# A change to a kernel

A Trainium2 kernel in raw Bass. Each change is traced through the code before it is run; then its result is given, and at the end why.

## The inputs

From the reference program:

~~~python
D_MODEL = 1024
BATCH = 1
SEQ = 512
DEPTH = 2
N_A = (DEPTH + 1) // 2
N_B = DEPTH - N_A
GLA_HEADS = 4
QK_DIM = D_MODEL // 2
V_DIM = D_MODEL
DK = QK_DIM // GLA_HEADS
DV = V_DIM // GLA_HEADS
GATE_RANK = 16
GATE_NORMALIZER = 16.0
CHUNK = 64
A_IN_DIM = 2 * QK_DIM + V_DIM + GATE_RANK + V_DIM
SB_HEADS = 16
SB_HEAD_DIM = D_MODEL // SB_HEADS
SB_DIM = SB_HEADS * SB_HEAD_DIM
Q_BLOCK = 128
N_GROUPS = 4
EXPERTS_PER_GROUP = 4
N_EXPERTS = N_GROUPS * EXPERTS_PER_GROUP
TOP_K = 2
D_EXPERT = D_MODEL // 2
RMS_EPS = 1e-6
kernel_name = "yoco_gla_stickbreaking_hmoe"
_drawn_inputs = setup_inputs
def setup_inputs(seed: int = 0) -> dict:
    key = jax.random.key(seed)
    ks = iter(jax.random.split(key, 32))
    f32 = jnp.float32
    def nrm(shape, scale):
        return jax.random.normal(next(ks), shape, f32) * scale
    def gain(shape):
        return 1.0 + 0.01 * jax.random.normal(next(ks), shape, f32)
    D = D_MODEL
    return {
        "x": jax.random.normal(next(ks), (BATCH, SEQ, D), f32),
        "a_norm": gain((N_A, D)),
        "a_w_in": nrm((N_A, D, A_IN_DIM), D ** -0.5),
        "a_w_gk2": nrm((N_A, GATE_RANK, QK_DIM), GATE_RANK ** -0.5),
        "a_b_gk2": nrm((N_A, QK_DIM), 0.01),
        "a_o_norm": gain((N_A, DV)),
        "a_w_out": nrm((N_A, V_DIM, D), V_DIM ** -0.5),
        "kv_norm": gain((D,)),
        "w_kv": nrm((D, 2 * SB_DIM), D ** -0.5),
        "b_norm": gain((N_B, D)),
        "b_w_q": nrm((N_B, D, SB_DIM), D ** -0.5),
        "b_w_out": nrm((N_B, SB_DIM, D), SB_DIM ** -0.5),
        "m_norm": gain((DEPTH, D)),
        "m_w_group": nrm((DEPTH, D, N_GROUPS), D ** -0.5),
        "m_b_group": nrm((DEPTH, N_GROUPS), 0.01),
        "m_w_expert": nrm((DEPTH, D, N_EXPERTS), D ** -0.5),
        "m_b_expert": nrm((DEPTH, N_EXPERTS), 0.01),
        "m_w_gate": nrm((DEPTH, N_EXPERTS, D, D_EXPERT), D ** -0.5),
        "m_w_up": nrm((DEPTH, N_EXPERTS, D, D_EXPERT), D ** -0.5),
        "m_w_down": nrm((DEPTH, N_EXPERTS, D_EXPERT, D), D_EXPERT ** -0.5),
        "final_norm": gain((D,)),
    }
def setup_inputs(seed=0):
    import zlib
    import numpy as np
    out = dict(_drawn_inputs(seed))
    spreads = {}
    factors = {'a_b_gk2': 3.748,
     'kv_norm': 4.57,
     'b_norm': 7.94,
     'm_b_group': 2.79,
     'm_b_expert': 3.998,
     'final_norm': 5.898}
    for name, (base, spread) in spreads.items():
        noise = np.random.default_rng([zlib.crc32(name.encode()), seed]).standard_normal(out[name].shape)
        drawn = base * np.exp(spread * noise) if base else spread * noise
        out[name] = __import__('jax').numpy.asarray(drawn.astype(out[name].dtype))
    for name, factor in factors.items():
        out[name] = (out[name] * factor).astype(out[name].dtype)
    return out
~~~

## The kernel

This version passes the check below. Parts that the changes do not touch are left out, as marked.

~~~python
from contextlib import ExitStack
import concourse.bass as bass
import numpy as np
from concourse import mybir
F32 = mybir.dt.float32
F32R = mybir.dt.float32r
BF16 = mybir.dt.bfloat16
I32 = mybir.dt.int32
U32 = mybir.dt.uint32
ALU = mybir.AluOpType
ACT = mybir.ActivationFunctionType
AX = mybir.AxisListType
P = 128
D = 1024
T = 512
NT = T // P
KT = D // P
EPS = 1e-6
LAYERS = 2
GH, DK, DV, RANK, CHUNK = 4, 128, 256, 16, 64
# ... lines 21 to 24 left out
NCH = T // CHUNK
# ... lines 26 to 30 left out
ZC = 5 * T // 2
# ... lines 32 to 45 left out
BK = 4
BN = 512
BW = BK * BN
RAW, PAIR_SLOTS = 4, 6
SPLIT = 2
A_BLOCKS = 16
E_BLOCKS = 6
L_BLOCKS = A_BLOCKS + NE * E_BLOCKS
# ... lines 54 to 58 left out
        for ins in instructions:
# ... lines 60 to 62 left out
def trunk(nc, x, a_norm, a_w_in, a_w_gk2, a_b_gk2, a_o_norm, a_w_out, kv_norm, w_kv, b_norm, b_w_q,
          b_w_out, m_norm, m_w_group, m_b_group, m_w_expert, m_b_expert, m_w_gate, m_w_up, m_w_down,
          final_norm, out):
    with ExitStack() as ctx:
# ... lines 67 to 70 left out
        rows = nc.dram_tensor("normed_rows", [T, D], F32).ap()
        row_quarters = rows.rearrange("t (q c) -> (t q) c", q=4)
        table = nc.dram_tensor("output_table", [ROWS, D], F32).ap()
        h = sb("h", [P, NT, D])
        with nc.sbuf_tensor("xn_r", [P, NT * D], F32R) as xn_r:
            pass
        xn = sb("xn", [P, NT, D])
        with nc.sbuf_tensor("xT_f", [P, 4, BW], F32) as xT_f:
            pass
        xT_hi = sb("xT_hi", [P, KT, T], F32R)
        xT_lo = sb("xT_lo", [P, KT, T], F32R)
        raw = sb("raw", [P, RAW, BW])
        with nc.sbuf_tensor("w_f", [P, 4, BW], F32) as w_f:
# ... lines 84 to 86 left out
        with nc.sbuf_tensor("s_f", [P, 2 * ZC], F32) as s_f:
# ... lines 88 to 91 left out
        gain = sb("gain", [P, D])
        with nc.sbuf_tensor("pad_r", [P, 14336 + DV], F32R) as pad_r:
            pass
        with nc.sbuf_tensor("pad_b", [P, 2 * (14336 + DV)], BF16) as pad_b:
            pass
        pad = sb("pad", [P, 14336 + DV])
# ... lines 98 to 101 left out
        before = sb("before", [P, P], BF16)
# ... lines 103 to 113 left out
        rstd = sb("rstd", [P, 16])
        decay = sb("decay", [P, GH, NCH])
# ... lines 116 to 125 left out
        raw_slots = [raw[:, s, :] for s in range(RAW)]
        hi_slots, lo_slots = ([w[:, s, :] for s in range(SPLIT)] for w in (w_hi, w_lo))
        pair_slots = [t[:, 2 * n:2 * n + 2, :] for t in (raw, w_f, xT_f) for n in range(2)]
        pair_slots.append(xn[:, :, :].rearrange("p (b i) n -> p b (i n)", b=2))
        for layer in range(LAYERS):
# ... lines 131 to 135 left out
        gate = region(6144, 2048).rearrange("p (h t) -> p h t", h=GH)
        lrT = pad[0:RANK, 4096:4096 + T]
        wgk2 = pad[0:RANK, 4096 + T:4096 + 2 * T]
        v = region(8192, 4096).rearrange("p (i n) -> p i n", i=NT)
# ... lines 140 to 146 stand in the diff
        rawf = raw[:, 0:2, :].rearrange("p s n -> p (s n)")
        wt = rawf[:, 0:5 * T]
        zt = [rawf[:, 5 * T:7 * T], rawf[:, 7 * T:8 * T], gain[:, :]]
        zt_first = xn[:, 0, :]
# ... lines 151 to 153 left out
        xg = pad[0:CAP, 3072:3072 + D]
        sil2, hid2, y2 = region(4096, 3 * P), region(4608, 3 * P), region(5120, 6 * P)
        xe = [s_f[:, ZC * n:ZC * n + KT * CAP].rearrange("p (k c) -> p k c", k=KT) for n in range(2)]
        he = [s_f[:, n:n + BK * CAP].rearrange("p (k c) -> p k c", k=BK) for n in (ZC + KT * CAP, KT * CAP)]
        sil = pad[0:CAP, 4096:4096 + F]
        hid = pad[0:CAP, 4608:4608 + F]
        y_sb = pad[0:CAP, 8192:8192 + D]
# ... lines 161 to 163 left out
        y_rows = [xn[:, i, :] for i in range(NT)] + [region(D * i, D) for i in range(NT)]
# ... lines 165 to 200 left out
        hT = [region(9216 + D * n, D) for n in range(2)]
# ... lines 202 to 208 left out
        ps = ctx.enter_context(nc.psum_tensor("ps", [P, 8, 512], F32))
# ... lines 210 to 215 left out
        A = sems("gains_loaded small_loaded hi_done act_chain ssq_done rs_first xT_hi_done panel_out lr_hi_done first_hi bc_out "
                 "gate_ln gate_exp ktok_out half_squared o_squared xn_scaled router_exp z_exp z_ln "
                 "weights_done oT_hi_done hT_out router_loaded rows_stored")
        V = sems("lo_done first_lo dve_chain gains_out qk_out lr_ready ms_ready diag_ready xn_ready xT_lo_done h_half gates_in "
                 "gate_abs gate_cum q_dec k_inv gate_toend k_toend att_out state_done og_ready r_ready hT_half "
                 "group_diff second_diff sel_ready places_ready tokens_ready quads_ready pos_ready last_list combined rstd_ready z_abs L_done L_lo_done oT_lo_done")
        M = sems("gains_tr bc_done blk_used xT_tr lr_done gates_done ktok_tr att_done upd_done inter_done out_half hT_tr logits_done "
# ... lines 223 to 238 left out
        ve, se, te, ge = nc.vector, nc.scalar, nc.tensor, nc.gpsimd
# ... lines 240 to 254 left out
        def pair_of(layer, p, g=0):
# ... lines 256 to 262 left out
        def used_before_split(c):
# ... lines 264 to 266 left out
            same = [L_BLOCKS * l + m for l in range(layer + 1) for m in range(A_BLOCKS) if L_BLOCKS * l + m < c]
# ... lines 268 to 275 left out
        streams = [[panel(a_w_in[0], c, k0) for c in a_cols for k0 in halves]
                   + [panel(a_w_out[0], c, k0) for c in (0, BN) for k0 in halves],
                   [panel(w_kv, c, k0) for c in (D, D + BN, 0, BN) for k0 in halves]
                   + [panel(b_w_q[0], c, k0) for c in (0, BN) for k0 in halves]
                   + [panel(b_w_out[0], c, k0) for c in (0, BN) for k0 in halves]]
        def expert_block(layer, kind, e, half):
            w = {"g": m_w_gate, "u": m_w_up, "d": m_w_down}[kind][layer]
            w = w[bass.ds(e, 1), :, :].rearrange("o k n -> (o k) n")
            if kind == "d":
                return w.rearrange("(p h b) n -> p h (b n)", h=2, b=2)[:, half:half + 1, :]
            return w.rearrange("(p h b) n -> p h (b n)", h=2, b=BK)[:, half:half + 1, :]
        def blocks_of(layer):
            return layer * L_BLOCKS + A_BLOCKS
        LOOPS = (NE - 4) // STEPS
# ... lines 290 to 297 stand in the diff
            return t.rearrange("p (g c) -> p g c", g=GROUPS)
        def out_halves(layer, j, half):
            at = 2 * half + j if layer == 0 and j < 2 else 2 * j + half
            return 2 * (NT - 1) * layer + at + 1
        def panel_banks(p):
            return slice(4 * (p % 2), 4 * (p % 2) + 4)
# ... lines 304 to 306 left out
        def block_of(part, r, i):
            first = {0: T * r, 1: T * r, 2: 2 * P * r, 3: T * r + 3 * P}[i]
            return slice(first, first + ZW[i])
# ... lines 310 to 317 left out
        def o_of(i):
            return psf[:, 2048 + 1024 * (i % 2):3072 + 1024 * (i % 2)]
# ... lines 320 to 322 left out
        def last_banks(layer, i):
            first = D * i if layer else D * min(i, 1)
            return psf[:, first:first + D]
        XT = [0, NT, None, 2 * NT]
        def tile_banks(turn, i):
            first = D * (i % 2) + (0 if turn == 1 else 2048)
            return psf[:, first:first + D]
# ... lines 330 to 345 left out
        def _(sp):
            def load(src, c):
                layer, n = divmod(c, L_BLOCKS)
                if n >= RAW:
                    sp.wait_ge(V["lo_done"], splits(c - RAW))
                elif layer:
                    sp.wait_ge(M["blk_used"], L_BLOCKS - 10 + 2 * (n // 2 + 1))
                sp.dma_start(raw_slots[raw_slot(c)].rearrange("p (k n) -> p k n", n=src.shape[2]), src).then_inc(raw_of(c)[0], 16)
            def load_pair(layer, p, blocks, g=0):
                B = blocks_of(layer)
                if p == OWN:
                    sp.wait_ge(A["rows_stored"], 16 * NT * (layer + 1))
                elif p > OWN:
                    sp.wait_ge(M["blk_used"], number(B + 2 * (p - PAIR_SLOTS - (p == OWN + 1)) + 2, g))
                elif p < 2:
                    sp.wait_ge(V["lo_done"], splits(B - 3 + 2 * p))
                else:
                    sp.wait_ge(M["blk_used"], B - 2 if p < 4 else B)
                for n, src in enumerate(blocks):
                    sp.dma_start(pair_slots[slot_of(p)][:, n, :].rearrange("p (k n) -> p k n", n=src.shape[2]),
                                 src).then_inc(pair_of(layer, p)[0], 16)
            def load_up(layer, p, e, half, g=0):
                load_pair(layer, p, [expert_block(layer, kind, e, half) for kind in "gu"], g)
            def load_down(layer, p, e, g=0):
                load_pair(layer, p, [expert_block(layer, "d", e, half) for half in (0, 1)], g)
            for i in range(NT):
                sp.dma_start(h[:, i, :], x[0, i * P:(i + 1) * P, :]).then_inc(x_loaded[i], 16)
# ... lines 373 to 375 left out
            with nc.allow_non_contiguous_dma(reason="512 gate biases and 16 columns a row"):
                for dst, src in ((lr_raw[:, :, :], a_w_in[0, :, GK0:GK0 + RANK].rearrange("(k p) r -> p k r", p=P)),
                                 (wgk2, a_w_gk2[0]), (bgk[:, :], a_b_gk2[0].rearrange("(h p) -> p h", p=P)),
                                 (onorm, a_o_norm[0].partition_broadcast(P))):
                    sp.dma_start(dst, src).then_inc(A["small_loaded"], 16)
            for layer in range(LAYERS):
# ... lines 382 to 389 stand in the diff
                B = blocks_of(layer)
                if layer:
                    sp.wait_ge(M["av_done"], PAIRS)
                for half in (0, 1):
                    load_up(layer, half, 0, half)
                def step(e, k, g=0):
# ... lines 396 to 398 left out
                    if isinstance(e, int) and e == 1:
                        sp.wait_ge(E["x_loaded0"], x_loads(layer, 0, -1))
# ... lines 401 to 403 left out
                with sp.Fori(0, LOOPS) as g:
# ... lines 405 to 408 left out
            for i in range(NT):
                if i == 2:
                    sp.wait_ge(A["xn_scaled"], LAYERS + 1)
                else:
                    sp.wait_ge(V["xn_ready"], NT * LAYERS + (1, 3, None, 4)[i])
                sp.dma_start(out[0, i * P:(i + 1) * P, :], xn[:, i, :]).then_inc(out_stored, 16)
            sp.wait_ge(out_stored, 16 * NT)
        @block.scalar
        def _(act):
            def split(c):
                act.wait_ge(*raw_of(c))
                if used_before_split(c):
                    act.wait_ge(M["blk_used"], used_before_split(c))
                hi, raw_block = hi_slots[split_slot(c)], raw_slots[raw_slot(c)]
                if gain_of(c) is None:
                    se.copy(hi, raw_block).then_inc(A["hi_done"], 1)
                    return
                for kk in range(BK):
                    n, cols = KT * gain_of(c) + BK * (c % 2) + kk, slice(BN * kk, BN * (kk + 1))
                    ins = se.activation(hi[:, cols], raw_block[:, cols], ACT.Copy, scale=gainT[:, n:n + 1])
                    if c == 0 and kk < BK - 1:
                        ins.then_inc(A["first_hi"], 1)
                ins.then_inc(A["hi_done"], 1)
            def load_small(pairs, done):
                with nc.allow_non_contiguous_dma(reason="512 gate biases and 20 router columns a row"):
                    for dst, src in pairs:
                        act.dma_start(dst, src).then_inc(done, 16)
# ... lines 436 to 451 left out
            def out_tiles(layer):
                def squares(j, first, last, n):
                    act.wait_ge(V["h_half"], h_halves(layer, j, last // BN - 1))
                    se.activation(xn[:, j, first:last], h[:, j, first:last], ACT.Square,
                                  accum_out=ss[:, n:n + 1]).then_inc(A["half_squared"], 1)
                def hT_out(j, width):
# ... lines 458 to 460 left out
                    se.copy(hT[j % 2][:, 0:width], psf[:, 0:width]).then_inc(A["hT_out"], 1)
                def rows_out(j):
                    act.dma_start(rows[j * P:(j + 1) * P, :], xn[:, j, :]).then_inc(A["rows_stored"], 16)
                for j in range(NT - 1):
                    squares(j, 0, D, j)
                    rsqrt_first(j, j + 1)
                    hT_out(j, D)
# ... lines 468 to 472 left out
                squares(j, BN, D, j + 1)
# ... lines 474 to 476 left out
                se.activation(xn[:, j, :], xn[:, j, :], ACT.Copy, scale=rstd[:, j:NT]).then_inc(A["xn_scaled"], 1)
# ... lines 478 to 483 left out
            def squares_of(event, i):
                wait_h(act, event, i)
                junk = {0: xn[:, i, :], 2: y_rows[2 * i], 4: region(4096 + D * i, D)}[event]
                se.activation(junk, h[:, i, :], ACT.Square, accum_out=ss[:, i:i + 1]).then_inc(A["ssq_done"], 1)
# ... lines 488 to 491 left out
            def tile_hi(turn, i):
                act.wait_ge(M["xT_tr"], XT[turn] + i + 1)
                se.copy(tile_of(xT_hi, i), tile_banks(turn, i).rearrange("p (k t) -> p k t", k=KT)).then_inc(A["xT_hi_done"], 1)
# ... lines 495 to 497 left out
            def panel_out_tokens(p, last_block, dst, func=ACT.Copy):
                act.wait_ge(M["blk_used"], last_block + 1)
                for i in range(NT):
                    ins = se.activation(dst[:, i, :], ps[:, 4 * (p % 2) + i, :], func, scale=rstd[:, i:i + 1])
# ... lines 502 to 508 left out
            act.wait_ge(V["lr_ready"], 1)
            se.copy(lr_hi, lr_raw[:, :, :]).then_inc(A["lr_hi_done"], 1)
# ... lines 511 to 529 left out
            act.wait_ge(V["gate_toend"], 1)
            se.activation(gate, gate, ACT.Exp, scale=1.0 / GATE_NORM).then_inc(A["gate_exp"], 1)
            for n in range(6, 10):
                split(n)
# ... lines 534 to 540 stand in the diff
            se.preload_act_table_set(LN_EXP)
            act.wait_ge(M["ktok_tr"], 1)
            se.copy(gate[:, 0:2, :], ps[:, 0:2, :]).then_inc(A["ktok_out"], 1)
            split(13)
            def o_squares(i):
# ... lines 546 to 557 stand in the diff
            o_squares(0)
            o_squares(1)
            o_first(0)
            o_squares(2)
            o_first(1)
            tile_hi(1, 0)
            o_squares(3)
# ... lines 565 to 574 stand in the diff
                    se.copy(xg_hi[:, 4 * f:4 * f + 4, :],
                            ps[:, 4 + f, 0:4 * CAP].rearrange("p (k c) -> p k c", k=4)).then_inc(S["x_hi"], 1)
            def silu(S, i, reuse=True):
                if reuse:
                    act.wait_ge(S["mul"], i)
                se.activation(sil, ps[0:CAP, 0, :], ACT.Silu).then_inc(S["silu"], 1)
            def h_hi(S, i, out):
                act.wait_ge(S["h_tr"], i + 1)
                se.copy(out, ps[:, 6, 0:BK * CAP].rearrange("p (k c) -> p k c", k=BK)).then_inc(S["h_hi"], 1)
            def silu_of_parts(i, used, g=0, reuse=True):
                act.wait_ge(M["blk_used"], number(used, g))
# ... lines 586 to 589 left out
            def y_out_of_parts(i, used, g=0, stored=None):
                act.wait_ge(M["blk_used"], number(used, g))
                if stored is not None:
                    act.wait_ge(E["y_stored"], 16 * Y_STORES * stored)
                se.copy(y2, psf[:, 1024:1024 + D - 2 * P]).then_inc(E["y_out"], 1)
            def y_out(S, i):
                se.copy(y_sb, psf[0:CAP, 1024:2048]).then_inc(S["y_out"], 1)
            def experts(layer):
# ... lines 598 to 610 left out
                def tile(j):
# ... lines 612 to 614 left out
                    for b, (kind, half) in enumerate((k, f) for k in "gud" for f in (0, 1)):
                        if b:
                            act.wait_ge(W["lo"], 6 * j + b)
                        src = expert_block(layer, kind, e, half)
                        act.dma_start(over_raw.rearrange("p (k n) -> p k n", n=src.shape[2]),
                                      src).then_inc(W["loaded"], 16)
# ... lines 621 to 623 left out
                        se.copy(hi_slots[b % SPLIT], over_raw).then_inc(W["hi"], 1)
# ... lines 625 to 633 left out
                act.wait_ge(M["blk_used"], B + NE * E_BLOCKS)
# ... lines 635 to 665 left out
            def oT_hi(q):
                act.wait_ge(M["av_done"], q + 1)
                se.copy(xT_hi[:, q, :], ps[:, 7, :]).then_inc(A["oT_hi_done"], 1)
# ... lines 669 to 697 left out
            se.activation(xn[:, 2, :], xn[:, 2, :], ACT.Copy, scale=rstd[:, 2:3]).then_inc(A["xn_scaled"], 1)
        @block.vector
        def _(dve):
            link = Chain(dve, V["dve_chain"])
            def split(c):
                if c:
                    dve.wait_ge(A["hi_done"], splits(c))
                lo, hi, raw_block = lo_slots[split_slot(c)], hi_slots[split_slot(c)], raw_slots[raw_slot(c)]
                if gain_of(c) is None:
                    ve.tensor_tensor(lo, raw_block, hi, ALU.subtract).then_inc(V["lo_done"], 1)
                    return
                for kk in range(BK):
                    n, cols = KT * gain_of(c) + BK * (c % 2) + kk, slice(BN * kk, BN * (kk + 1))
                    if c == 0:
                        dve.wait_ge(*((A["first_hi"], kk + 1) if kk < BK - 1 else (A["hi_done"], 1)))
                    ins = ve.scalar_tensor_tensor(lo[:, cols], raw_block[:, cols], gainT[:, n:n + 1], hi[:, cols],
                                                  ALU.mult, ALU.subtract)
                    if c == 0 and kk < BK - 1:
                        ins.then_inc(V["first_lo"], 1)
                ins.then_inc(V["lo_done"], 1)
            norms = [0]
            def refine(first, last, final=0):
                norms[0] += 1
                dve.wait_ge(A["rs_first"], norms[0])
                a, b, m, o = (t[:, first:last] for t in (y0, y1, ms, rstd))
# ... lines 723 to 730 left out
            def mean_square(event, first, last):
                dve.wait_ge(A["ssq_done"], NT * (event // 2) + last)
                ve.tensor_scalar(ms[:, first:last], ss[:, first:last], 1.0 / D, EPS, ALU.mult, ALU.add).then_inc(V["ms_ready"], 1)
# ... lines 734 to 736 left out
            def diagonals():
                for i in range(NT):
                    ve.tensor_scalar(diag[:, i, :], ident[:, :], rstd[:, i:i + 1], None, ALU.mult).then_inc(V["diag_ready"], 1)
            def normed(use, tiles=range(NT)):
                dve.wait_ge(G["gain_loaded"], 16 * (use + 1))
                for i in tiles:
                    ve.scalar_tensor_tensor(xn[:, i, :], h[:, i, :], rstd[:, i:i + 1], gain[:, :],
                                            ALU.mult, ALU.mult).then_inc(V["xn_ready"], 1)
            def tile_lo(turn, i):
                dve.wait_ge(A["xT_hi_done"], XT[turn] + i + 1)
                ve.tensor_tensor(tile_of(xT_lo, i), tile_banks(turn, i).rearrange("p (k t) -> p k t", k=KT), tile_of(xT_hi, i),
                                 ALU.subtract).then_inc(V["xT_lo_done"], 1)
            def panel_out_features(p, last_block, dst, scale=1.0):
                dve.wait_ge(M["blk_used"], last_block + 1)
# ... lines 751 to 759 left out
            def out_tiles(layer):
                B, squared = blocks_of(layer), (NT + 1) * layer
                ve.memset(beats, 0.0)
                def add(j, half):
                    if j < NT - 1:
                        dve.wait_ge(M["out_half"], out_halves(layer, j, half))
# ... lines 766 to 772 stand in the diff
                                                   r_bias[:, layer, :], ALU.mult, ALU.add)
                def times_gain(half):
                    cols = slice(half * BN, (half + 1) * BN)
                    return ve.tensor_tensor(xn[:, j, cols], h[:, j, cols], gain[:, cols], ALU.mult)
                for j in range(NT - 1):
# ... lines 778 to 780 left out
                    ve.tensor_scalar(ms[:, j:j + 1], ss[:, j:j + 1], 1.0 / D, EPS, ALU.mult, ALU.add).then_inc(V["ms_ready"], 1)
# ... lines 782 to 788 left out
                link(ve.tensor_scalar(ms[:, NT:NT + 1], ss[:, j:NT], 1.0 / D, EPS, ALU.mult, ALU.add))
# ... lines 790 to 793 left out
                ve.tensor_copy(hT[j % 2][:, BN:D], ps[:, 1, :]).then_inc(V["hT_half"], 1)
                dve.wait_ge(A["half_squared"], squared + NT + 1)
                ve.scalar_tensor_tensor(ms[:, j:NT], ss[:, NT:NT + 1], 1.0 / D, ms[:, NT:NT + 1],
# ... lines 797 to 808 left out
            ve.tensor_tensor(lr_raw[:, :, :], lr_raw[:, :, :], gainT[:, 0:KT].unsqueeze(2).broadcast_to([P, KT, RANK]),
                             ALU.mult).then_inc(V["lr_ready"], 1)
            dve.wait_ge(A["lr_hi_done"], 1)
            ve.tensor_tensor(lr_lo, lr_raw[:, :, :], lr_hi, ALU.subtract).then_inc(V["lr_ready"], 1)
# ... lines 813 to 819 left out
            ve.tensor_tensor(lrT, ps[0:RANK, 7, :], rstd_row[0:RANK, :], ALU.mult).then_inc(V["lr_ready"], 1)
            split(3)
            dve.wait_ge(M["gates_done"], 1)
# ... lines 823 to 831 left out
            panel_out_features(2, 3, qT, DK ** -0.5)
# ... lines 833 to 840 left out
            ve.tensor_tensor(gate_c, cum_c[:, :, CHUNK - 1:CHUNK].broadcast_to([P, GH * NCH, CHUNK]), cum_c,
# ... lines 842 to 862 left out
            def state_of(c):
                dve.wait_ge(M["upd_done"], c + 1)
                if c >= 4:
                    dve.wait_ge(M["inter_done"], c - 3)
# ... lines 867 to 875 left out
            def o_mean(i):
                dve.wait_ge(A["o_squared"], GH * (i + 1))
                heads = slice(GH * i, GH * (i + 1))
                ve.tensor_scalar(ms[:, heads], ss[:, heads], 1.0 / DV, EPS, ALU.mult, ALU.add).then_inc(V["ms_ready"], 1)
            def gated(i):
# ... lines 881 to 890 stand in the diff
            split(13)
            o_mean(0)
            state_of(4)
            state_of(5)
# ... lines 895 to 898 left out
            o_mean(2)
            tile_lo(1, 0)
            gated(2)
            o_mean(3)
# ... lines 903 to 912 stand in the diff
                    ve.tensor_tensor(xg_lo[:, 4 * f:4 * f + 4, :],
                                     ps[:, 4 + f, 0:4 * CAP].rearrange("p (k c) -> p k c", k=4),
                                     xg_hi[:, 4 * f:4 * f + 4, :], ALU.subtract).then_inc(S["x_lo"], 1)
            def mul(S, i, reuse=True):
# ... lines 917 to 1136 left out
            def oT_lo(q):
                dve.wait_ge(A["oT_hi_done"], q + 1)
                ve.tensor_tensor(xT_lo[:, q, :], ps[:, 7, :], xT_hi[:, q, :], ALU.subtract).then_inc(V["oT_lo_done"], 1)
# ... lines 1140 to 1149 left out
            dve.wait_ge(V["lo_done"], splits(B + 13))
# ... lines 1151 to 1168 left out
            def final_rows(i, factor=True):
                if factor:
                    normed(2, [i])
                else:
                    ve.tensor_tensor(xn[:, i, :], h[:, i, :], gain[:, :], ALU.mult).then_inc(V["xn_ready"], 1)
# ... lines 1174 to 1187 left out
        def _(pe):
            def three(o, a_hi, a_lo, b_hi, b_lo, start, stop):
                te.matmul(o, a_hi, b_hi, start=start, stop=False)
                te.matmul(o, a_hi, b_lo, start=False, stop=False)
                return te.matmul(o, a_lo, b_hi, start=False, stop=stop)
            def transposed_tile(turn, event, i):
# ... lines 1194 to 1196 left out
                for k in range(KT):
                    ins = te.transpose(tile_banks(turn, i)[:, P * k:P * (k + 1)], h[:, i, P * k:P * (k + 1)], ident[:, :])
                ins.then_inc(M["xT_tr"], 1)
            def rstd_row_sums(event):
                pe.wait_ge(V["diag_ready"], NT * (event // 2 + 1))
                for i in range(NT):
                    ins = te.matmul(ps[:, 6, P * i:P * (i + 1)], neg_one[:, :].bitcast(F32), diag[:, i, :],
                                    start=i == 0, stop=True, skip_group_check=True)
                ins.then_inc(M["bc_done"], 1)
            def dense_first(p, c, turn, event, first, between, between_half, behind=lambda i: None):
                def half(j, n):
                    by_quarters = c + n + j == 0
                    if not by_quarters:
                        pe.wait_ge(V["lo_done"], splits(c + n))
                    pe.wait_ge(V["xT_lo_done"], XT[turn] + j + 1)
                    if event == 2 and j >= 2:
                        pe.wait_ge(V["combined"], added(0, NT - 1, 2))
                    for kk in range(BK):
                        k, s = BK * n + kk, split_slot(c + n)
                        if by_quarters:
                            pe.wait_ge(*((V["first_lo"], kk + 1) if kk < BK - 1 else (V["lo_done"], 1)))
                        part, wide = slice(P * j, P * (j + 1)), slice(BN * kk, BN * (kk + 1))
                        ins = three(ps[:, 4 * (p % 2) + j, :], xT_hi[:, k, part], xT_lo[:, k, part],
                                    hi_slots[s][:, wide], lo_slots[s][:, wide], start=k == 0, stop=k == KT - 1)
                    if j == NT - 1:
                        ins.then_inc(M["blk_used"], 1)
                transposed_tile(turn, event, 0)
                first()
                for j in range(NT):
# ... lines 1226 to 1228 left out
                    half(j, 0)
                    if j < NT - 1:
                        transposed_tile(turn, event, j + 1)
                        behind(j + 1)
# ... lines 1233 to 1239 stand in the diff
                    pe.wait_ge(V["lo_done"], splits(c + n))
                    for kk in range(BK):
                        k = BK * n + kk
                        for j in range(4):
                            part = slice(P * j, P * (j + 1))
                            wide = slice(BN * kk, BN * (kk + 1))
                            cols = slice(BN * kk + P * j, BN * kk + P * (j + 1))
                            o = ps[:, 4 * (p % 2) + j, :]
                            s = split_slot(c + n)
                            if feature_major:
                                ops = hi_slots[s][:, cols], lo_slots[s][:, cols], xT_hi[:, k, :], xT_lo[:, k, :]
# ... lines 1251 to 1257 stand in the diff
            pe.wait_ge(G["consts"], 1)
            def gate_input(k):
                if k == 0:
                    pe.wait_ge(V["lr_ready"], 2)
                ins = three(ps[0:RANK, 7, :], lr_hi[:, k, :], lr_lo[:, k, :], xT_hi[:, k, :], xT_lo[:, k, :],
# ... lines 1263 to 1265 left out
            def low_rank():
                for k in range(KT):
                    gate_input(k)
            def token_factors():
# ... lines 1270 to 1281 stand in the diff
            dense(4, 6, False)
            pe.wait_ge(V["qk_out"], 2)
            dense(5, 8, False)
            pe.wait_ge(A["panel_out"], 2)
            dense(6, 10, False)
            pe.wait_ge(V["k_inv"], 1)
            pe.wait_ge(A["panel_out"], 3)
            for i in range(NT):
                for j in range(GH):
                    t = slice(P * i, P * (i + 1))
                    ins = te.matmul(ps[:, 4 + i, P * j:P * (j + 1)], kinv[:, j, t], qT[:, j, t], start=True, stop=True)
# ... lines 1293 to 1295 left out
            for i in range(NT):
                for j in range(GH):
                    ins = te.transpose(ps[:, i, P * j:P * (j + 1)], kT[:, j, P * i:P * (i + 1)], ident[:, :])
# ... lines 1299 to 1302 left out
            def rows_of(c):
                return slice(CHUNK * (c % 2), CHUNK * (c % 2 + 1))
            def updates(i):
                chunks = [c for c in (2 * i, 2 * i + 1) if c < NCH - 1]
# ... lines 1307 to 1311 left out
                for j in range(GH):
                    for c in chunks:
                        a = 1024 * (c % 2) + DV * j
                        ins = te.matmul(psf[:, a:a + DV], ktok[rows_of(c), i, DK * j:DK * (j + 1)],
                                        v[rows_of(c), i, DV * j:DV * (j + 1)], start=True, stop=True)
                        if j == GH - 1:
                            ins.then_inc(M["upd_done"], 1)
            def within(i):
# ... lines 1320 to 1322 left out
                if i >= 2:
                    pe.wait_ge(A["o_squared"], GH * (i - 1))
                for j in range(GH):
                    te.matmul(o_of(i)[:, DV * j:DV * (j + 1)], att[:, i, P * j:P * (j + 1)],
                              v[:, i, DV * j:DV * (j + 1)], start=j % 2 == 0, stop=True, skip_group_check=True)
            def between_chunks(i):
                chunks = [c for c in (2 * i, 2 * i + 1) if c]
                pe.wait_ge(V["state_done"], GH * chunks[-1])
                for j in range(GH):
                    for c in chunks:
                        ins = te.matmul(o_of(i)[rows_of(c), DV * j:DV * (j + 1)],
                                        qT[:, j, CHUNK * c:CHUNK * (c + 1)], states[c % 4][:, j, :],
                                        start=False, stop=True, skip_group_check=True)
                        if j == GH - 1:
                            ins.then_inc(M["inter_done"], 1)
            def og_transposed(i):
                pe.wait_ge(V["og_ready"], i + 1)
                if i >= 2:
                    pe.wait_ge(V["xT_lo_done"], XT[1] + i - 1)
                for k in range(KT):
                    ins = te.transpose(tile_banks(1, i)[:, P * k:P * (k + 1)], xn[:, i, P * k:P * (k + 1)], ident[:, :])
# ... lines 1344 to 1348 left out
                between_chunks(i - 1)
                within(i)
            between_chunks(NT - 1)
            def out_proj(layer):
# ... lines 1353 to 1359 stand in the diff
                            pe.wait_ge(V["lo_done"], splits(block))
                            if n == 0 and layer:
                                pe.wait_ge(V["oT_lo_done"], PAIRS)
                        if layer == 0 and n + b == 0:
                            pe.wait_ge(V["xT_lo_done"], XT[1] + j + 1)
# ... lines 1365 to 1371 stand in the diff
                        if b == 0:
                            between()
                    if j < NT - 1:
                        ins.then_inc(M["out_half"], 1)
                def h_transposed_to(j, ks):
                    pe.wait_ge(V["h_half"], h_halves(layer, j, ks[-1] // BK))
                    if j:
                        pe.wait_ge(A["hT_out"], NT * layer + j)
                    for k in ks:
                        ins = te.transpose(psf[:, P * k:P * (k + 1)], h[:, j, P * k:P * (k + 1)], ident[:, :])
                    ins.then_inc(M["hT_tr"], 1)
                def logits(j, ks):
                    for k in ks:
# ... lines 1385 to 1389 left out
                        ins = te.matmul(ps[:, 2 + j % 2, NR * j:NR * (j + 1)], hT[j % 2][:, P * k:P * (k + 1)], r_w[:, k, :],
# ... lines 1391 to 1396 left out
                    h_transposed_to(last, range(BK))
                if layer == 0:
                    og_transposed(0)
                    og_transposed(1)
# ... lines 1401 to 1409 stand in the diff
                    logits(0, range(KT))
                    h_transposed_to(1, range(KT))
                    half(2, 1)
                    logits(1, range(KT))
                    half(last, 0)
                    h_transposed_to(2, range(KT))
                else:
                    for j in range(NT):
                        half(j, 0)
                        if j:
                            h_transposed_to(j - 1, range(KT))
                        if j < last:
                            half(j, 1)
                            if j:
                                logits(j - 1, range(KT))
                half(last, 1, two_tiles)
# ... lines 1426 to 1428 left out
            def every(n, k):
                return slice(k, k + n * (P - 1) + 1, n)
            def x_transposed(S, i, loads):
                pe.wait_ge(S["x_loaded0"], loads)
                for f in (0, 1):
                    for k in range(4):
                        ins = te.transpose(ps[:, 4 + f, CAP * k:CAP * (k + 1)],
                                           xg[:, every(KT, 4 * f + k)], ident[0:CAP, 0:CAP])
                    ins.then_inc(S["x_tr"], 1)
            def up_block(which, half, slot, used):
                for kk in range(BK):
                    k = BK * half + kk
                    wide = slice(BN * kk, BN * (kk + 1))
                    ins = three(ps[0:CAP, which, :], xg_hi[:, k, :], xg_lo[:, k, :], hi_slots[slot][:, wide],
                                lo_slots[slot][:, wide], start=k == 0, stop=k == KT - 1)
                ins.then_inc(used, 1)
            def down_block(half, slot, used, a_hi, a_lo):
                for kk in range(2):
                    k = 2 * half + kk
                    for n in range(2):
                        wide = slice(D * kk + BN * n, D * kk + BN * (n + 1))
                        ins = three(ps[0:CAP, 2 + n, :], a_hi[:, k, :], a_lo[:, k, :], hi_slots[slot][:, wide],
                                    lo_slots[slot][:, wide], start=k == 0, stop=k == BK - 1)
                ins.then_inc(used, 1)
            def h_transposed(S, i):
                pe.wait_ge(S["mul"], i + 1)
                for k in range(BK):
                    ins = te.transpose(ps[:, 6, CAP * k:CAP * (k + 1)], hid[:, every(BK, k)], ident[0:CAP, 0:CAP])
                ins.then_inc(S["h_tr"], 1)
            def lists(n_lists, bank, width):
                pe.wait_ge(V["places_ready"], n_lists)
                for n in range(2 * NT):
                    ins = te.matmul(ps[0:CAP, bank, 0:2 * width], row_b[:, n, :], ids_b[:, n, :, 0:width],
                                    start=n == 0, stop=n == 2 * NT - 1)
                ins.then_inc(M["lists_done"], 1)
            def experts(layer):
                B, I = blocks_of(layer), NE * layer
                def column_tiles(kind, bank, ks, last_k, stationary, weights, width):
                    parts = (2, 4)[kind]
                    rows = P // parts
                    for k in ks:
                        for n in range(parts):
                            ins = te.matmul(ps[rows * n:rows * (n + 1), bank + kind, 0:width // parts],
# ... lines 1472 to 1474 left out
                def up(i, p, m, g=0, reuse=True):
# ... lines 1476 to 1478 left out
                    for kind in (0, 1):
                        for n in (0, 1):
# ... lines 1481 to 1489 left out
                            if kind == 1:
                                ins.then_inc(M["blk_used"], 2)
                def down(i, p, m, g=0):
# ... lines 1493 to 1499 left out
                    def w_block(k, parts, part):
                        first = D * (k % 2) + D // parts * part
                        return w[:, k // 2, first:first + D // parts]
                    for kind in (1, 0):
                        ins = column_tiles(kind, 2, range(BK), BK - 1, h_block, w_block, D)
                    ins.then_inc(M["blk_used"], 2)
                def down_by_token(i, p):
# ... lines 1507 to 1515 left out
                    ins.then_inc(M["blk_used"], 2)
# ... lines 1517 to 1699 left out
        def _(pool):
# ... lines 1701 to 1746 left out
            ge.tensor_tensor(sg3, sg3, onorm.unsqueeze(1).broadcast_to([P, NT * GH, DV]), ALU.mult).then_inc(G["sg_ready"], 1)
            def experts(layer):
# ... lines 1749 to 1774 left out
                for i in range(1, NE):
# ... lines 1776 to 1778 left out
                    for n in range(2):
                        pool.dma_start(table[bass.ds((i - 1) * CAP, HALF), D // 2 * n:D // 2 * (n + 1)],
                                       y2[HALF * n:HALF * (n + 1), 0:D // 2]).then_inc(E["y_stored"], 16)
                    for n in range(4):
                        pool.dma_start(table[bass.ds((i - 1) * CAP + HALF, REST), D // 4 * n:D // 4 * (n + 1)],
                                       y2[REST * n:REST * (n + 1), D // 2:D - 2 * P]).then_inc(E["y_stored"], 16)
# ... lines 1785 to 1840 left out
~~~

## The check

Each version is built for the chip and then run in the instruction-level simulator with its race detector on. The run must end, and the outputs must be finite and agree with the reference within bounds. A version can fail by a data race, a semaphore race, a deadlock, NaN or inf, wrong values, a read of memory that it has not written, or a refusal by the build. The simulator fills memory that was never written with NaN and refuses most reads of bytes that still belong to an earlier tile.

## Change 1, to the kernel above

~~~diff
--- before.py
+++ after.py
@@ -140,7 +140,9 @@
         states = [region(n, 1024).rearrange("p (h e) -> p h e", h=GH) for n in (12288, 13312, 2048, 3072)]
         reset = region(12288, T)
         onorm = region(14336, DV)
-        sg = raw[:, 2:4, :].rearrange("p s n -> p (s n)").rearrange("p (i n) -> p i n", i=NT)
+        sg = xn[:, :, :]
+        o_copies = [s_f[:, D * n:D * (n + 1)] for n in range(2)]
+        squares_junk = [s_f[:, 2 * D + DV * n:2 * D + DV * (n + 1)] for n in range(2)]
         cum = xn[:, 0:2, :].rearrange("p a (b t) -> p (a b) t", b=2)
         kT1 = region(0, 4096).rearrange("p (q t) -> p q t", q=KT)
         qT1 = region(4096, 4096).rearrange("p (q t) -> p q t", q=KT)
@@ -290,8 +292,14 @@
         DENSE_LOADS = A_BLOCKS // RAW * 16
         LAST = 4 + E_BLOCKS * (NE - 2)
         Y_STORES = 6
-        def out_banks(j, half):
+        def out_banks(layer, j, half):
+            if layer == 0 and j < 2:
+                return ps[:, 4 + 2 * half + j, :]
             return ps[:, 4 + 2 * (j % 2) + half, :]
+        def bank_free(layer, j, half):
+            if layer == 0 and j < 4:
+                return h_halves(layer, half, j - 2)
+            return h_halves(layer, j - 2, half)
         def h_halves(layer, j, half):
             return 2 * NT * layer + 2 * j + half + 1
         def by_group(t):
@@ -382,8 +390,6 @@
                 for n, src in enumerate(streams[layer]):
                     if layer == 0 and n < 2:
                         continue
-                    if layer == 0 and n == A_BLOCKS - 2:
-                        sp.wait_ge(V["og_ready"], NT)
                     if layer and n == RAW:
                         sp.wait_ge(E["x_loaded3"], outputs_loaded(0, 3))
                     load(src, layer * L_BLOCKS + n)
@@ -534,7 +540,6 @@
             panel_out_tokens(4, 7, v[:, :, BN:2 * BN])
             split(10)
             split(11)
-            act.wait_ge(V["lo_done"], 12)
             panel_out_tokens(5, 9, sg[:, :, 0:BN], ACT.Silu)
             split(12)
             panel_out_tokens(6, 11, sg[:, :, BN:2 * BN], ACT.Silu)
@@ -546,12 +551,13 @@
                 act.wait_ge(M["inter_done"], 2 * i + 1)
                 o = o_of(i)
                 if i < NT - 1:
-                    se.copy(xn[:, i, :], o)
-                if i >= 2:
-                    act.wait_ge(A["o_squared"], GH * (i - 1))
+                    if i >= 2:
+                        act.wait_ge(V["og_ready"], i - 1)
+                    se.copy(o_copies[i % 2], o)
                 for j in range(GH):
-                    junk = 1024 * (i % 2) + DV * j
-                    se.activation(s_f[:, junk:junk + DV], o[:, DV * j:DV * (j + 1)], ACT.Square,
+                    if GH * i + j >= 2:
+                        act.wait_ge(A["o_squared"], GH * i + j - 1)
+                    se.activation(squares_junk[j % 2], o[:, DV * j:DV * (j + 1)], ACT.Square,
                                   accum_out=ss[:, GH * i + j:GH * i + j + 1]).then_inc(A["o_squared"], 1)
             def o_first(i):
                 rsqrt_first(GH * i, GH * (i + 1))
@@ -565,10 +571,11 @@
             o_first(2)
             tile_hi(1, 1)
             o_first(3)
+            act.wait_ge(M["inter_done"], NCH - 1)
+            split(14)
             tile_hi(1, 2)
+            split(15)
             tile_hi(1, 3)
-            split(14)
-            split(15)
             def x_hi(S, i):
                 for f in (0, 1):
                     act.wait_ge(S["x_tr"], 2 * i + (f + 1))
@@ -766,7 +773,7 @@
                     else:
                         dve.wait_ge(M["blk_used"], B - 2 + 2 * half)
                     d = h[:, j, half * BN:(half + 1) * BN]
-                    ve.tensor_tensor(d, d, out_banks(j, half), ALU.add).then_inc(V["h_half"], 1)
+                    ve.tensor_tensor(d, d, out_banks(layer, j, half), ALU.add).then_inc(V["h_half"], 1)
                 def logits_in(j):
                     dve.wait_ge(M["logits_done"], NT * layer + j + 1)
                     return ve.scalar_tensor_tensor(lg[:, j, :], ps[:, 2 + j % 2, NR * j:NR * (j + 1)], rstd[:, j:j + 1],
@@ -881,10 +888,10 @@
                 refine(GH * i, GH * (i + 1))
                 dve.wait_ge(G["sg_ready"], 1)
                 for j in range(GH):
-                    o = xn[:, i, DV * j:DV * (j + 1)]
-                    src = o if i < NT - 1 else o_of(i)[:, DV * j:DV * (j + 1)]
-                    ins = ve.scalar_tensor_tensor(o, src, rstd[:, GH * i + j:GH * i + j + 1],
-                                                  sg[:, i, DV * j:DV * (j + 1)], ALU.mult, ALU.mult)
+                    cols = slice(DV * j, DV * (j + 1))
+                    src = o_copies[i % 2][:, cols] if i < NT - 1 else o_of(i)[:, cols]
+                    ins = ve.scalar_tensor_tensor(xn[:, i, cols], src, rstd[:, GH * i + j:GH * i + j + 1],
+                                                  sg[:, i, cols], ALU.mult, ALU.mult)
                 ins.then_inc(V["og_ready"], 1)
             for c in range(4):
                 state_of(c)
@@ -903,10 +910,10 @@
             tile_lo(1, 1)
             gated(3)
             tile_lo(1, 2)
+            split(14)
             tile_lo(1, 3)
+            split(15)
             router_weights(0)
-            split(14)
-            split(15)
             def x_lo(S, i):
                 for f in (0, 1):
                     dve.wait_ge(S["x_hi"], 2 * i + (f + 1))
@@ -1233,7 +1240,7 @@
                     else:
                         between_half()
                     half(j, 1)
-            def dense(p, c, feature_major, middle=lambda: None):
+            def dense(p, c, feature_major, middle=lambda: None, behind_k=lambda k: None):
                 for n in (0, 1):
                     if n:
                         middle()
@@ -1251,7 +1258,9 @@
                             else:
                                 ops = xT_hi[:, k, part], xT_lo[:, k, part], hi_slots[s][:, wide], lo_slots[s][:, wide]
                             ins = three(o, *ops, start=k == 0, stop=k == KT - 1)
-                    ins.then_inc(M["blk_used"], 1)
+                        if kk == BK - 1:
+                            ins.then_inc(M["blk_used"], 1)
+                        behind_k(k)
             def gains_transposed():
                 pe.wait_ge(A["gains_loaded"], 16 * 5)
                 te.transpose(ps[:, 7, 0:5 * KT], gain_rows, ident[0:5 * KT, 0:5 * KT]).then_inc(M["gains_tr"], 1)
@@ -1270,12 +1279,15 @@
                 pe.wait_ge(G["consts"], 2)
                 rstd_row_sums(0)
             dense_first(0, 0, 0, 0, gains_transposed, low_rank, token_factors)
-            pe.wait_ge(V["lr_ready"], 3)
-            for i in range(GH):
-                ins = te.matmul(ps[:, 4 + i, :], wgk2[:, DK * i:DK * (i + 1)], lrT, start=True, stop=True)
-            ins.then_inc(M["gates_done"], 1)
+            def gate_rows(i):
+                if i == 0:
+                    pe.wait_ge(V["lr_ready"], 3)
+                if i < GH:
+                    ins = te.matmul(ps[:, 4 + i, :], wgk2[:, DK * i:DK * (i + 1)], lrT, start=True, stop=True)
+                    if i == GH - 1:
+                        ins.then_inc(M["gates_done"], 1)
             pe.wait_ge(A["panel_out"], 1)
-            dense(2, 2, True)
+            dense(2, 2, True, behind_k=gate_rows)
             pe.wait_ge(V["gates_in"], GH)
             dense(3, 4, True)
             pe.wait_ge(V["qk_out"], 1)
@@ -1353,7 +1365,7 @@
                 c = L_BLOCKS * layer + 12
                 def half(j, n, between=lambda: None):
                     if j >= 2:
-                        pe.wait_ge(V["h_half"], h_halves(layer, j - 2, n))
+                        pe.wait_ge(V["h_half"], bank_free(layer, j, n))
                     for b in (0, 1):
                         block = c + 2 * n + b
                         if j == 0:
@@ -1365,7 +1377,7 @@
                         for kk in range(BK):
                             k, slot = BK * b + kk, split_slot(block)
                             part, wide = slice(P * j, P * (j + 1)), slice(BN * kk, BN * (kk + 1))
-                            ins = three(out_banks(j, n), xT_hi[:, k, part], xT_lo[:, k, part],
+                            ins = three(out_banks(layer, j, n), xT_hi[:, k, part], xT_lo[:, k, part],
                                         hi_slots[slot][:, wide], lo_slots[slot][:, wide], start=k == 0, stop=k == KT - 1)
                         if j == NT - 1:
                             ins.then_inc(M["blk_used"], 1)
@@ -1401,9 +1413,10 @@
                     pe.wait_ge(A["o_squared"], GH * (NT - 1))
                     half(0, 0)
                     og_transposed(2)
+                    half(1, 0)
                     og_transposed(3)
-                    for j, n in ((1, 0), (0, 1), (1, 1)):
-                        half(j, n)
+                    half(0, 1)
+                    half(1, 1)
                     pe.wait_ge(V["xT_lo_done"], XT[1] + NT)
                     h_transposed_to(0, range(KT))
                     half(2, 0)
~~~

### Trace

1. Hunks in order.
- `sg` moves from raw slots 2-3 to all of `xn`. New `o_copies` cover s_f 0:1024 and 1024:2048; new `squares_junk` covers 2048:2304 and 2304:2560.
- `out_banks` gains `layer`; `bank_free` is new.
- SP loses its `og_ready` wait before block 14.
- ACT loses `lo_done` 12 before panel 5 leaves.
- `o_squares` copies o into s_f, waits `og_ready`, and alternates two junk slots.
- ACT splits 14 and 15 move between `tile_hi` calls, behind `inter_done` 7.
- DVE `add` takes the new banks, `gated` reads `o_copies`, and splits 14/15 move.
- PE `dense` gains `behind_k`; the gate matmuls move inside `dense(2, 2, True)`.
- PE `out_proj` uses the new banks and issues half(1,0) before `og_transposed(3)`.

2. Sizes. `s_f` is [P, 2*ZC] with ZC = 5*512/2 = 1280, so 2560 columns. The copies end at 2048 and the second junk slot at 2048+512 = 2560, exactly at the edge. `sg` is [P, 4, 1024], the shape of the old view, so every `sg[:, i, cols]` stays legal. Columns 2048:2560 are new for this phase; lines 88 to 91 and 103 to 113 are left out, so other names on them cannot be listed.

3. Does the `sg` write destroy live `cum` data in `xn[:, 0:2]`? The write is `panel_out_tokens(5, 9, sg...)` on ACT, after `act.wait_ge(V["gate_toend"], 1)`. The printed DVE reader `ve.tensor_tensor(gate_c, cum_c[...] ...)` feeds that stage. Any reader earlier on DVE is behind that semaphore. The later k_toend stage has its exponential in `gate`, not `xn`. Lines 842 to 862 are left out; nothing printed reads `cum` there.

4. The lost `lo_done` 12 guarded raw slots 2 and 3, which held blocks 10 and 11 when `sg` lived there. `sg` no longer touches raw, so that hazard goes with it. Likewise SP's load of block 14 overwrites raw slot 2 and waits for `lo_done` of block 10; block 15 waits for block 11. Those are the only owners that these two loads overwrite.

5. Gate matmuls. Could they miss free banks or form a cycle? `dense(2, ...)` uses banks 4*(2%2) = 0 to 3, and gate_rows writes banks 4 to 7. k = 0 waits `lr_ready` 3; k = 0..3 issue i = 0..3, and `gates_done` rises at i = 3. k = 4..7 do nothing. `lr_ready` 3 comes from the DVE read of `ps[0:RANK, 7, :]`, which also needs rstd_row, so banks 7 and 6 have been consumed. DVE performs `split(3)` before waiting `gates_done`; block 2 was split earlier in that order, so block 2's matmuls can reach k = 3. Block 3 is not needed for it.

6. A second cycle: `gates_done` now stands behind `pe.wait_ge(A["panel_out"], 1)`. If ACT waited for a gate product before its first panel copy, it would hang. The first panel is finished by `dense_first` and needs no gate value. ACT's lines 511 to 529 are left out, so its place there is unseen; no printed line makes a cycle. `gates_in` GH still precedes dense(3), which reuses banks 4 to 7.

7. `o_squares`, by hand. i = 0: copy to slot 0, squares with indices 0..3. Index 2 waits `o_squared` 1, so index 0 has finished with junk 0; index 3 waits 2. i = 1, j = 0 is index 4 and waits 3, so index 2 is done. Index 15 waits 14, which releases index 13. Parity holds because GH is 4.

8. The copy for i = 2 overwrites slot 0 and waits `og_ready` 1, meaning gated(0) has read it. Circular? gated(0) needs `rs_first` from `o_first(0)`, which ACT issues before `o_squares(2)`. DVE's gated(0) call is in left-out lines 895 to 898, before the printed `o_mean(2)`, or earlier; the calls gated(2) and gated(3) are printed after. i = 3 makes no copy but its squares follow on ACT after the i = 2 work. No cycle appears: the states 0 to 4 that inter_done 5 needs precede or do not depend on gated(1).

9. `gated`: output and sg operand are the same elements of `xn`, at identical positions, so reading and overwriting them in one streamed instruction is in order. The other source is SBUF `s_f` or, for i = 3, one PSUM operand; all start at partition 0. gated waits `sg_ready`, after Pool's multiply of `sg3`. The definition of `sg3` is left out.

10. PE banks in layer 0. Issue order is (0,0) in bank 4, (1,0) in bank 5, (0,1) in bank 6, (1,1) in bank 7. At the first two, o_of(2) occupied banks 4 and 5; PE waited `o_squared` 12, so tile 2's squares are finished and its copy preceded them on ACT's FIFO. DVE takes tile 2 from SBUF. Does half(0,1) overwrite o_of(3) in bank 6 under gated(3)? `og_transposed(3)` stands before it and waits `og_ready` 4. That closes both bank 6 and bank 7.

11. Reuse: (2,0) bank 4 waits h_halves(0,0,0) = 1, add(0,0). (2,1) bank 5 waits h_halves(0,1,0) = 3, add(1,0). (3,0) bank 6 waits 2, add(0,1). (3,1) bank 7 waits 4, add(1,1). `out_halves` gives 1, 2, 3, 4 for (0,0), (1,0), (0,1), (1,1), the new issue order exactly. `add` reads through the same `out_banks`. Layer 1 evaluates to the old formulas in both functions.

12. half(1,0) before og_transposed(3): it needs `xT_lo_done` NT+2, from `tile_lo(1, 1)`, printed before `gated(3)`. Its weights are blocks 12 and 13, and `lo_done` for them was met in half(0,0). No dependence runs back to it.

13. Splits 14 and 15. ACT order: inter_done 7, split 14, tile_hi 2, split 15, tile_hi 3. `inter_done` gets 2*4-1 = 7 increments, NCH-1 = 7, so all state, att and qT matmuls have finished, PE completing matmuls in order. The extra slots' location is left out; with blocks 12 and 13 still live until the last token tile, they lie elsewhere. DVE does tile_lo 2, split 14, tile_lo 3, split 15; the tile_lo 3 dependence reaches only og_transposed(3), which precedes half(0,1), the first user of block 14. No hang.

14. Later `xn` writes: ACT's `squares(0, ...)` waits h_half 2, hence half(0,1), hence all four og transposes are issued and complete before it. xT_lo_done NT+NT still precedes `h_transposed_to(0)`, which takes banks 0 and 1.

15. Weighing. No printed line gives a fault. The riskiest new access is the bank 6/7 write against gated(3)'s PSUM read, closed by `pe.wait_ge(V["og_ready"], i + 1)` at i = 3. Remaining doubt lies in unseen users of `xn` and s_f 2048:2560, and in ACT's order around the first panel copy. The forecast is a pass.

Verdict before the run: it passes the check (chance of passing: 79 in 100).

### Result

The version passed the check. It also gave the right result on a Trainium2 chip.

## Why change 1 passed

A near version failed with a data race:

~~~text
PsumBankConflict: PSUM bank conflict (core 0): DVE READ(ps) and the earlier PE WRITE(ps) both use PSUM bank 6, partitions 0-31, and nothing orders them: the earlier instruction is PE instruction #802 and engine DVE is only synchronized with PE instructions through #761.
Prior Instruction I-3839 :  PE Matmult out=[dt.float32@ps_set+3072:[[4096, 128], [1, 512]]] in=[dt.float32r@w_hi_set+3072:[[4096, 128], [1, 512]], dt.float32r@xT_lo_set+1152:[[4096, 128], [1, 128]]] start_tensor_calc=False stop_tensor_calc=False tile_size=(128, 128) tile_position=(0, 0) 
[cut]
~~~

From that version to this one:

~~~diff
--- before.py
+++ after.py
@@ -293,6 +293,12 @@
         LAST = 4 + E_BLOCKS * (NE - 2)
         Y_STORES = 6
-        def out_banks(j, half):
+        def out_banks(layer, j, half):
+            if layer == 0 and j < 2:
+                return ps[:, 4 + 2 * half + j, :]
             return ps[:, 4 + 2 * (j % 2) + half, :]
+        def bank_free(layer, j, half):
+            if layer == 0 and j < 4:
+                return h_halves(layer, half, j - 2)
+            return h_halves(layer, j - 2, half)
         def h_halves(layer, j, half):
             return 2 * NT * layer + 2 * j + half + 1
@@ -768,5 +774,5 @@
                         dve.wait_ge(M["blk_used"], B - 2 + 2 * half)
                     d = h[:, j, half * BN:(half + 1) * BN]
-                    ve.tensor_tensor(d, d, out_banks(j, half), ALU.add).then_inc(V["h_half"], 1)
+                    ve.tensor_tensor(d, d, out_banks(layer, j, half), ALU.add).then_inc(V["h_half"], 1)
                 def logits_in(j):
                     dve.wait_ge(M["logits_done"], NT * layer + j + 1)
@@ -1360,5 +1366,5 @@
                 def half(j, n, between=lambda: None):
                     if j >= 2:
-                        pe.wait_ge(V["h_half"], h_halves(layer, j - 2, n))
+                        pe.wait_ge(V["h_half"], bank_free(layer, j, n))
                     for b in (0, 1):
                         block = c + 2 * n + b
@@ -1372,5 +1378,5 @@
                             k, slot = BK * b + kk, split_slot(block)
                             part, wide = slice(P * j, P * (j + 1)), slice(BN * kk, BN * (kk + 1))
-                            ins = three(out_banks(j, n), xT_hi[:, k, part], xT_lo[:, k, part],
+                            ins = three(out_banks(layer, j, n), xT_hi[:, k, part], xT_lo[:, k, part],
                                         hi_slots[slot][:, wide], lo_slots[slot][:, wide], start=k == 0, stop=k == KT - 1)
                         if j == NT - 1:
~~~

The order decides it: `half(1, 0)` is now issued before `og_transposed(3)`, so PE has not yet met `og_ready` 4. At that point `gated(3)` may still read `o_of(3)`, columns 3072:4096 of `psf`, which are banks 6 and 7.

The new `out_banks` sends layer 0's (0,0) and (1,0) to banks 4 and 5 and (0,1) and (1,1) to 6 and 7. The first two follow the `o_squared` 12 wait, and tile 2 is read from `o_copies`; the last two follow `og_transposed(3)`, whose `pe.wait_ge(V["og_ready"], i + 1)` needs `gated(3)` finished.

The near version kept `4 + 2 * (j % 2) + half`, which puts (1,0) in bank 6. Its message names a PE write to bank 6 with `xT_lo_set+1152`, that is k = 2 and token tile 1, so `half(1, 0)`. The DVE read is likely `gated(3)`'s. `bank_free` and the DVE `add` move with the banks.

The rule is the PSUM page's: no two engines on one bank and quadrant at once. The message enforces it. The page reports such overlaps as errors on trn2; the near version was not run on a chip.

The trace in hindsight. The forecast was right. Steps 10 and 11 decided it: step 10 found that banks 6 and 7 wait for `og_ready` 4 while banks 4 and 5 rest on `o_squared` 12, and step 11 recounted the reuse waits as 1, 3, 2, 4. Steps 3, 6, 8, 9 and 13 leaned on left-out lines: readers of `cum`, ACT's order around the first panel copy, the place of `gated(0)`, the definition of `sg3`, and the slots of blocks 14 and 15. The pass settles those doubts for the simulator, and the correct chip run agrees.

To carry over. When a matmul is issued ahead of the wait that used to precede it, list the PSUM banks it writes and check that every reader of them on another engine is already waited for; move the bank map, its reader and the reuse wait together.
